# A change to a kernel

A Trainium2 kernel in raw Bass. Each change is traced through the code before it is run; then its result is given, and at the end why.

## The inputs

From the reference program:

~~~python
D_MODEL = 1024
BATCH = 1
SEQ = 2048
DEPTH = 1
ATTN_HEADS = 8
KV_HEADS = 2
Q_PER_KV = ATTN_HEADS // KV_HEADS
HEAD_DIM = 64
D_ATTN = ATTN_HEADS * HEAD_DIM
D_KV = KV_HEADS * HEAD_DIM
WINDOW = 128
BLOCK = 128
NUM_BUCKETS = 32
MAX_DISTANCE = 128
D_SSM = 512
SSM_GROUP = 16
N_SSM_GROUPS = D_SSM // SSM_GROUP
SSM_STATE = 64
N_DIRS = 2
N_BRANCHES = 2
EPS = 1e-6
NEG_INF = -1e30
D_IN = D_ATTN + 2 * D_KV + D_ATTN + 2 * D_SSM + N_BRANCHES * D_MODEL
SPLITS = (D_ATTN,
          D_ATTN + D_KV,
          D_ATTN + 2 * D_KV,
          2 * D_ATTN + 2 * D_KV,
          2 * D_ATTN + 2 * D_KV + D_SSM,
          2 * D_ATTN + 2 * D_KV + 2 * D_SSM)
D_MIX = D_MODEL
ATTN_HEADS_2 = 4
QK_NOPE_DIM = 128
QK_ROPE_DIM = 64
QK_HEAD_DIM = QK_NOPE_DIM + QK_ROPE_DIM
V_HEAD_DIM = 128
ATTN_WIDTH = ATTN_HEADS_2 * V_HEAD_DIM
Q_LORA_RANK = 256
KV_LORA_RANK = 128
ROPE_THETA = 10000.0
Q_BLOCK = 128
LRU_WIDTH = D_MIX - ATTN_WIDTH
LRU_HEADS = 4
CONV_WIDTH = 4
LRU_C = 8.0
def setup_inputs(seed=0):
    out = dict(first_inputs(seed))
    for name, value in second_inputs(seed + 1).items():
        if name != "x":
            out[name + "_2"] = value
    return out
def setup_inputs(seed=0):
    import zlib
    import numpy as np
    out = dict(_drawn_inputs(seed))
    spreads = {}
    factors = {'norm_gain': 5.748,
     'b_gate': 8.0,
     'attn_sink': 8.0,
     'ssm_a_re': 64.0,
     'ssm_a_im': 2.793,
     'ssm_log_dt': 2.903,
     'ssm_b_re': 3.746,
     'ssm_b_im': 3.616,
     'ssm_c_re': 3.399,
     'ssm_c_im': 3.391,
     'b_glu': 8.0,
     'norm1_g_2': 3.147,
     'q_a_norm_2': 7.001,
     'kv_a_norm_2': 4.613,
     'q_norm_2': 8.0,
     'k_norm_2': 8.0,
     'lru_ba_2': 28.549,
     'lru_bx_2': 20.953,
     'attn_out_norm_2': 11.848,
     'lru_out_norm_2': 11.089,
     'b_router_group_2': 17.292,
     'b_router_expert_2': 20.927,
     'conv_b_2': 2.756,
     'norm2_g_2': 4.729}
    for name, (base, spread) in spreads.items():
        noise = np.random.default_rng([zlib.crc32(name.encode()), seed]).standard_normal(out[name].shape)
        drawn = base * np.exp(spread * noise) if base else spread * noise
        out[name] = __import__('jax').numpy.asarray(drawn.astype(out[name].dtype))
    for name, factor in factors.items():
        out[name] = (out[name] * factor).astype(out[name].dtype)
    return out
~~~

## The kernel

This version passes the check below. Parts that the changes do not touch are left out, as marked.

~~~python
from contextlib import ExitStack
import numpy as np
import concourse.bass as bass
from concourse import mybir
F32 = mybir.dt.float32
I32 = mybir.dt.int32
U32 = mybir.dt.uint32
ALU = mybir.AluOpType
ACT = mybir.ActivationFunctionType
AX = mybir.AxisListType
ADD, SUB, MUL, MAX, MIN = ALU.add, ALU.subtract, ALU.mult, ALU.max, ALU.min
BYP = ALU.bypass
S, D, EPS = 2048, 1024, 1e-6
NT = S // 128
G = 32
NBLK = 63
TWO_PI = 6.283185307179586
MAGIC = 12582912.0
# ... lines 19 to 24 stand in the diff
        self.sems, self.count, self.value, self.emits = {}, {}, {}, False
    def sem(self, name):
        if name not in self.sems:
            self.sems[name] = self.ctx.enter_context(self.nc.semaphore("s_" + name))
        return self.sems[name]
    def inc(self, name, *event, by=1):
        self.count[name] = self.count.get(name, 0) + by
        if event:
            self.value[(name,) + event] = self.count[name]
        return self.sem(name), by
    def dma(self, name, *event):
        return self.inc(name, *event, by=16)
    def at(self, name, *event):
        if any(isinstance(x, int) and x < 0 for x in event):
            return self.sem(name), 0
        return self.sem(name), self.value[(name,) + event] if self.emits else 0
# ... lines 41 to 55 left out
        self.do, self.seen = engine, {}
    def wait_ge(self, sem, value):
        if value > self.seen.get(sem.name, 0):
            self.seen[sem.name] = value
            self.do.wait_ge(sem, value)
def build(nc, T, out):
    ctx = ExitStack()
    with ctx:
        K = Counts(nc, ctx)
        inc, dma, at, last = K.inc, K.dma, K.at, K.last
        arena = ctx.enter_context(nc.sbuf_tensor("arena", [128, 207 * 256], F32))
        pst = ctx.enter_context(nc.psum_tensor("pst", [128, 8, 512], F32))
        def reg(kb, *shape):
            o = int(round(kb * 256))
            n = 1
            for x in shape:
                n *= x
            assert o + n <= 207 * 256, (kb, shape)
            v = arena[:, o:o + n]
            if len(shape) == 2:
                v = v.rearrange("p (a b) -> p a b", a=shape[0])
            if len(shape) == 3:
                v = v.rearrange("p (a b c) -> p a b c", a=shape[0], b=shape[1])
            return v
        def dram(name, shape):
            return nc.dram_tensor(name, shape, F32, kind="Internal").ap()
        x2d = dram("x2d", [NT, 128, 1024])
        zad = dram("zad", [4, 128, S])
        biasd = dram("biasd", [128, 8, 384])
        zsd = dram("zsd", [4, 128, S])
        sgd = dram("sgd", [16, 128, S])
# ... lines 87 to 93 stand in the diff
            return pst[:, i, 0:n]
        def bc(a, dim, shape):
            return a.unsqueeze(dim).to_broadcast(shape)
# ... lines 97 to 99 left out
        def mm(t, o, pairs):
            for i, (l, r) in enumerate(pairs):
                x = t.do.matmul(o, l, r, start=(i == 0), stop=(i == len(pairs) - 1))
            return x
        def trs(t, pairs):
            for o, i in pairs:
                x = t.do.transpose(o, i, ident[0:i.shape[0], 0:i.shape[0]])
            return x
        def acopy(a, o, i, scale=None, bias=None):
            if scale is None and bias is None:
                return a.do.activation(o, i, ACT.Copy)
            return a.do.activation(o, i, ACT.Identity, bias=0.0 if bias is None else bias,
                                   scale=1.0 if scale is None else scale)
        def vcopy(v, o, i, scale=None, bias=None):
            if scale is None and bias is None:
                return v.do.tensor_copy(o, i)
            if bias is None:
                return v.do.tensor_scalar(o, i, scale, None, MUL)
            return v.do.tensor_scalar(o, i, 1.0 if scale is None else scale, bias, MUL, ADD)
        def tt(v, s, o, a, b, op, *event):
            own(v, s).tensor_tensor(o, a, b, op).then_inc(*inc(s, *event))
        def ts(v, s, o, a, s1, s2, o1, o2, *event):
            own(v, s).tensor_scalar(o, a, s1, s2, o1, o2).then_inc(*inc(s, *event))
# ... lines 123 to 126 left out
        SM = 192
        ident = reg(SM, 128)
# ... lines 129 to 132 left out
        small = reg(SM + 2, 512)
# ... lines 134 to 149 left out
        WS = [reg(128, 4096), reg(144, 4096)]
# ... lines 151 to 203 left out
        Ug = reg(64, G, 256)
        Ust = reg(96, 2, 32, 128)
        def sp_u(s):
            s.do.dma_start(WS[0], T["w_u"]).then_inc(*dma("ld_w0", "w_u"))
        def te_u(t):
            w3 = WS[0].rearrange("p (k n) -> p k n", k=8)
# ... lines 210 to 255 left out
        def sp_bias(s):
# ... lines 257 to 263 left out
            src = bass.AP(tensor=bd.tensor, offset=0, ap=[[1, 128], [512, 8], [1, 384]])
# ... lines 265 to 296 left out
        r8 = reg(168.5, 64)
        sgn = reg(168.75, 4)
        dcol = reg(168.875, 32)
# ... lines 300 to 406 left out
        PARTS = ["g0", "g1", "g2", "g3", "zs", "za"]
        WSRC = {"za": T["w_za"], "zs": T["w_zg"][0], "g0": T["w_zg"][1], "g1": T["w_zg"][2], "g2": T["w_zg"][3],
                "g3": T["w_zg"][4]}
        PSLOT = [1, 0, 1, 0, 1, 0]
        def pj_stage(n):
            return reg(96 + 2 * (n % 4), 512) if n < PRE2 else reg(164.5 + 2 * (n % 2), 512)
        def pj_stored(n):
            return at(f"st_pg{n % 4}" if n < PRE2 else f"st_sg{n % 2}", "pj", n)
        def pj_weights(k):
            return at("ld_wac" if k else "ld_w1", "pj", k)
        def pj_free(n):
            return at("proj_ac", "tile", n) if n < 64 else at("pjz_ve", "tile", n)
        def sp_proj_first(s):
            s.do.dma_start(WS[1], WSRC["g0"]).then_inc(*dma("ld_w1", "pj", 0))
        def te_proj(t, n):
# ... lines 422 to 424 left out
            w3 = WS[PSLOT[k]].rearrange("p (k n) -> p k n", k=8)
# ... lines 426 to 429 left out
        def ac_proj(a, n):
# ... lines 431 to 437 left out
            else:
                if n >= PRE2 + 2:
                    a.wait_ge(*pj_stored(n - 2))
                ready_prep(a)
            a.wait_ge(*at("proj_pe", "tile", n))
            if PARTS[k][0] == "z":
                a.do.activation(o, bank(b), ACT.Tanh, scale=0.5).then_inc(*inc("proj_ac", "tile", n))
                dst = (zad if PARTS[k] == "za" else zsd)[m][:, u * 512:(u + 1) * 512]
                ready = at("pjz_ve", "tile", n)
            else:
# ... lines 448 to 452 left out
                a.do.activation(o, o, ACT.Copy, scale=0.5, bias=0.5).then_inc(*inc("proj_ac", "half", n))
                dst = sgd[gi][:, u * 512:(u + 1) * 512]
                ready = at("proj_ac", "half", n)
            if n < PRE2:
                a.wait_ge(*ready)
                a.do.dma_start(dst, o).then_inc(*dma(f"st_pg{n % 4}", "pj", n))
# ... lines 459 to 461 left out
        def ve_proj(v, n):
            if n < 64:
                return
            b, o = 5 + n % 3, pj_stage(n)
            v.wait_ge(*at("proj_ac", "tile", n))
            v.do.tensor_scalar(o, o, 0.5, 0.5, MUL, ADD).then_inc(*inc("pjz_ve"))
            tt(v, "pjz_ve", o, o, bank(b), MUL, "tile", n)
        def sp_proj(s, n):
# ... lines 470 to 473 left out
            if n < 64:
                dst = sgd[k * 4 + m][:, u * 512:(u + 1) * 512]
                s.wait_ge(*at("proj_ac", "half", n))
            else:
                dst = (zad if PARTS[k] == "za" else zsd)[m][:, u * 512:(u + 1) * 512]
                s.wait_ge(*at("pjz_ve", "tile", n))
# ... lines 480 to 493 stand in the diff
                e.wait_ge(*at(f"st_rg{r}", "rot", q2))
        def ready_prep(e):
            e.wait_ge(*at("mat_ve", "QA", 7))
            e.wait_ge(*at("u_pe", "Ug", 30))
            pw_stored(e, 7)
        def sp_mat(s):
            for q4 in range(8):
                s.wait_ge(*at("prm_ve", "turns"))
                pw_stored(s, q4 - 1)
                s.do.dma_start(BC.rearrange("p a b c -> p (a b c)"), T["bc"][q4]).then_inc(*dma("ld_bc", "bc", q4))
# ... lines 504 to 514 stand in the diff
            for q4 in range(8):
                c8_ = slice(8 * q4, 8 * q4 + 8)
                B1, B2, C1, C2 = (BC[:, k, :, :] for k in range(4))
                v.wait_ge(*at("ld_bc", "bc", q4))
                v.wait_ge(*at("ld_sgn", "dcol"))
                ts(v, q, B2, B2, sgn[:, 1:2], None, MUL, BYP)
# ... lines 521 to 527 stand in the diff
                tt(v, q, b1, b1, x2, ADD)
                tt(v, q, b2, B2, cr, MUL)
                tt(v, q, x2, B1, ci, MUL)
                tt(v, q, b2, b2, x2, SUB)
                for d in range(2):
                    cl = slice(8 * q4 + d, 8 * q4 + 8, 2)
                    ld = slice(d, 8, 2)
# ... lines 535 to 547 left out
                    ar, ai = bc(ar, 3, sh_), bc(ai, 3, sh_)
                    k1, k2 = bc(C1[:, ld, :], 2, sh_), bc(C2[:, ld, :], 2, sh_)
                    x_ = tp_.rearrange("p g (k c) -> p g k c", k=9)
                    o = CAs[:, :, d * 144:(d + 1) * 144].rearrange("p g (k c) -> p g k c", k=9)
                    tt(v, q, x_, ai, k2, MUL)
                    tt(v, q, o, ar, k1, MUL)
                    tt(v, q, o, o, x_, ADD)
                    o = QAs[:, :, d * 144:(d + 1) * 144].rearrange("p g (k c) -> p g k c", k=9)
# ... lines 556 to 561 stand in the diff
            for q2 in range(16):
                cl = slice(4 * q2, 4 * q2 + 4)
# ... lines 564 to 566 left out
                for j in range(8):
                    n = 1 << j
                    uc = bc(Uj[:, 0, j, cl], 2, [128, 4, n])
                    us = bc(Uj[:, 1, j, cl], 2, [128, 4, n])
# ... lines 571 to 573 left out
                    tt(p, q, x_, s_, us, MUL)
# ... lines 575 to 577 left out
                    tt(p, q, so, c_, us, MUL)
                    tt(p, q, so, so, x_, ADD, *(["rot", q2] if j == 7 else []))
                dst = rotd[2 * q2:2 * q2 + 2].rearrange("g p (r n) -> r p g n", r=2)
                p.wait_ge(*at(q, "rot", q2))
# ... lines 582 to 706 stand in the diff
                acc += (16 * len(PARTS) - PRE2) / (4 * G + 1)
                now = []
# ... lines 709 to 713 left out
                made.append(now)
            made[-1] += range(n, 16 * len(PARTS))
# ... lines 716 to 851 stand in the diff
        qT = reg(96, 4, S)
        kT = reg(160, S)
        V = reg(168, 16, 128)
        def qkv_evac(n):
            return at("qkv_ve" if n % 2 else "qkv_ac", "tile", n)
        def qkv_done(e):
            e.wait_ge(*qkv_evac(22))
            e.wait_ge(*qkv_evac(23))
        def sp_qkv(s):
            s.wait_ge(*at("proj_pe", "tile", 95))
            s.do.dma_start(WS[0], T["w_q"]).then_inc(*dma("ld_w0", "w_q"))
            s.wait_ge(*at("glu_pe", "glu", 15))
            s.do.dma_start(WS[1][:, 0:2048], T["w_kv"]).then_inc(*dma("ld_w1", "w_kv"))
            sp_mod(s)
            s.wait_ge(*at("st_bias", "bias"))
            s.do.dma_start(bias, biasd).then_inc(*dma("ld_bias", "bias"))
        def qkv_bank_free(n):
            if n < 3:
# ... lines 870 to 876 stand in the diff
            wq = WS[0].rearrange("p (k n) -> p k n", k=8)
            wkv_ = WS[1][:, 0:2048].rearrange("p (k n) -> p k n", k=8)
            t.wait_ge(*at("ld_w0", "w_q"))
            for n in range(24):
                m, u = n // 4, n % 4
                us = slice(u * 512, (u + 1) * 512)
# ... lines 883 to 904 left out
        def ac_qkv(a):
            ac_mod(a)
            glu_done(a)
            for n in range(0, 24, 2):
# ... lines 909 to 912 left out
                acopy(a, o, i, scale=scale).then_inc(*inc("qkv_ac", "tile", n))
# ... lines 914 to 991 left out
        bias = reg(176, 8, 384)
# ... lines 993 to 1003 left out
        def col4(j):
            return slice(j % 4 * 4, j % 4 * 4 + 4)
        def head(j, a, kv):
            return 2 * kv + a, 4 * kv + 2 * (j % 2) + a
        def PT_evac(x):
            return at("win_ve" if x % 2 else "win_ac", "PT", x)
        def te_win_score(t, j, a):
            n = j // 2
# ... lines 1012 to 1018 stand in the diff
                                kT[rows, k0 * 128:k1 * 128], start=True, stop=True)
            x.then_inc(*inc("win_pe", "score", j, a))
        def ve_win_score(v, j, a):
# ... lines 1022 to 1025 left out
            v.wait_ge(*at("ld_bias", "bias"))
            v.wait_ge(*at("bias_ve", "nsk"))
            v.wait_ge(*at("win_pe", "PT", TURN[j - 3] - 1) if j >= 4 else at("mod_ve", "mod"))
            for kv in range(2):
                x, h = head(j, a, kv)
                c = j % 4 * 4 + x
                v.do.tensor_tensor_reduce(Pb[j % 4][:, x, 0:nk], bank(2 * a + kv)[:, 0:nk], bias[:, h, c0:c0 + nk],
                                          1.0, nsk[:, h:h + 1], ADD, MIN, mx[:, c:c + 1]
                                          ).then_inc(*inc("win_ve", "P", j, a, kv))
        def ac_win_score(a_, j, a):
            k0, k1 = keys(j)
            for kv in range(2):
# ... lines 1038 to 1040 left out
                a_.wait_ge(*at("win_ve", "P", j, a, kv))
                a_.do.activation(p, p, ACT.Exp, bias=mx[:, c:c + 1], scale=-1.0, accum_out=rs[:, c:c + 1]
                                 ).then_inc(*inc("win_ac", "P", j, a, kv))
        def ve_win_sink(v, j):
            h0 = 2 * (j % 2)
            v.wait_ge(*at("win_ve", "P", j, 1, 1))
            v.wait_ge(*at("win_po", "P", j - 4))
            v.do.tensor_tensor(es[:, col4(j)].rearrange("p (k a) -> p k a", k=2),
                               mx[:, col4(j)].rearrange("p (k a) -> p k a", k=2),
                               nsk.rearrange("p (k m) -> p k m", k=2)[:, :, h0:h0 + 2], SUB
                               ).then_inc(*inc("win_ve", "es", j))
        def ac_win_sink(a, j):
            a.wait_ge(*at("win_ve", "es", j))
            a.do.activation(es[:, col4(j)], es[:, col4(j)], ACT.Exp).then_inc(*inc("win_ac", "es", j))
        def ve_win_sum(v, j):
            v.wait_ge(*at("win_ac", "es", j))
            tt(v, "win_ve", es[:, col4(j)], es[:, col4(j)], rs[:, col4(j)], ADD)
            own(v, "win_ve").reciprocal(es[:, col4(j)], es[:, col4(j)]).then_inc(*inc("win_ve", "recip", j))
# ... lines 1059 to 1101 left out
                s.wait_ge(*at("win_ve", "O", 8 * (g - 1) - 1) if g >= 2 else at("qkv_pe", "tile", 23))
# ... lines 1103 to 1162 left out
        def win_done(e):
            e.wait_ge(*at("win_ve", "O", JOBS - 1))
            e.wait_ge(*at("win_ve", "O", JOBS - 2))
# ... lines 1166 to 1171 left out
        BW = [reg(128, 8, 128), reg(132, 8, 128)]
        def gate_stored(e, d):
            for n in range(4 * d, 4 * d + 4):
                e.wait_ge(*pj_stored(n))
        def sp_br(s):
            win_done(s)
            for d in range(8):
                i = d % 2
                s.wait_ge(*at("br_pe", "ssm", d - 2, 3))
                s.do.dma_start(BW[i].rearrange("p a b -> p (a b)"), T["w_br"][d]).then_inc(*dma(f"ld_w{i}", "w_br", d))
# ... lines 1182 to 1186 left out
        def br_bank_free(b):
# ... lines 1188 to 1191 left out
            return at("win_ve", "O", JOBS - 2 + b - 6)
        def te_br(t):
            win_done(t)
            for d in range(8):
                t.wait_ge(*at(f"ld_w{d % 2}", "w_br", d))
                for u in range(4):
                    us = slice(u * 512, (u + 1) * 512)
                    t.wait_ge(*(at("br_ve", "m1", d - 1, u) if d else br_bank_free(2 * u)))
# ... lines 1200 to 1206 stand in the diff
            for d in range(8):
                for u in range(4):
                    us = slice(u * 512, (u + 1) * 512)
                    v.wait_ge(*at("br_pe", "attn", d, u))
                    v.wait_ge(*at(f"ld_sga{d % 2}", "sg", d))
                    tt(v, "br_ve", m1, bank(2 * u), sga[d % 2][:, us], MUL, "m1", d, u)
                    v.wait_ge(*at("br_pe", "ssm", d, u))
# ... lines 1214 to 1217 left out
        def br_done(e):
            e.wait_ge(*at("br_ve", "sum", 7, 3))
            e.wait_ge(*at("br_pe", "ssm", 7, 3))
# ... lines 1221 to 1231 left out
        def sp_out(s):
# ... lines 1233 to 1236 left out
            for i in range(NT + 1):
                if i < NT:
# ... lines 1239 to 1242 left out
                    s.wait_ge(*at("out_ve", "x2", i))
                    s.do.dma_start(x2d[i], x1[i % 2]).then_inc(*dma(f"st_x2{i % 2}", "x2", i))
# ... lines 1245 to 1747 left out
        def ac_qk_squares(a, i):
            q, c0 = "qk_ac", 8 * (i % 2)
            a.wait_ge(*at("qk_ve", "k", i))
            for h in range(8):
                n = 192 if h < 4 else 128
                src = (qt if h < 4 else kt)[:, 4 * (i % 2) + h % 4, :]
# ... lines 1754 to 1879 left out
        def ve_mla_score(v, n):
            r, c = SCORES[n]
            i, w = MROWS[r][1], score_width(n)
            two = pst[:, 2 * (n % 2):2 * (n % 2) + 2, :]
# ... lines 1884 to 1899 left out
        def ac_mla_score(a, n):
# ... lines 1901 to 1905 left out
            for x in range(2):
                a.wait_ge(*ring_free(n, x))
                a.do.activation(ring(n, x)[:, 0:w], bank(2 * (n % 2) + x)[:, 0:w], ACT.Exp,
                                bias=mn[:, r % 4, x, c:c + 1], scale=-1.0, accum_out=ls4[:, r % 4, x, c:c + 1]
# ... lines 1910 to 2308 left out
        WX = [reg(64, 6144), reg(128, 6144), reg(0, 6144)]
# ... lines 2310 to 2335 left out
        def ac_moe_turn(a, b):
            a.wait_ge(*at("moe_pe", "up", b - 2))
            for hb in range(2):
                a.wait_ge(*at("moe_pe", "turn", b, hb))
                for u in range(4):
                    k = 4 * hb + u
                    acopy(a, xT[b % 2][:, k, :], bank(hb)[:, u * 128:(u + 1) * 128], scale=modc[:, 24 + k:25 + k],
                          bias=modc[:, 16 + k:17 + k]
                          ).then_inc(*inc("moe_ac", *(["xT", b, hb] if u == 3 else [])))
        def te_moe_up(t, b):
            w3 = WX[b % 3][:, 0:4096].rearrange("p (k n) -> p k n", k=8)
# ... lines 2347 to 2363 left out
        def te_moe_down(t, b):
# ... lines 2365 to 2368 left out
            w3 = WX[b % 3][:, 4096:6144].rearrange("p (k n) -> p k n", k=2)
# ... lines 2370 to 2441 left out
            y_stored(s, TAILS[0] - 1)
        def tensor(t):
            te_norm(t)
# ... lines 2445 to 2450 stand in the diff
            te_win(t)
            te_br(t)
            te_out(t)
# ... lines 2454 to 2475 left out
            guarded(v, ve_moe_run)
        def scalar(a):
            ac_norm(a)
# ... lines 2479 to 2484 stand in the diff
            ac_win(a)
            ac_out(a)
            ac_ll(a)
# ... lines 2488 to 2526 left out
        def _(e):
            tensor(Lane(e))
        @block.vector
        def _(e):
            vector(Lane(e))
        @block.scalar
        def _(e):
            scalar(Lane(e))
        @block.gpsimd
        def _(e):
            gpsimd(Lane(e))
        @block.sync
        def _(e):
            sync(Lane(e))
def lay(x, norm_gain, w_in, b_gate, attn_sink, rel_bias_table, ssm_a_re, ssm_a_im, ssm_log_dt, ssm_b_re, ssm_b_im,
# ... lines 2542 to 2578 left out
    two = lambda a: np.concatenate([a, a], 0)
# ... lines 2580 to 2583 left out
    o["dcol"] = np.tile(ssm_d[0].reshape(G, 16).T, (8, 1))
# ... lines 2585 to 2630 left out
def kernel(**inputs):
# ... lines 2632 to 2635 left out
    T = {k[3:]: nc.dram_tensor(k, v.shape, mybir.dt.from_np(v.dtype), kind="ExternalInput").ap()
# ... lines 2637 to 2641 left out
~~~

## The check

Each version is built for the chip and then run in the instruction-level simulator with its race detector on. The run must end, and the outputs must be finite and agree with the reference within bounds. A version can fail by a data race, a semaphore race, a deadlock, NaN or inf, wrong values, a read of memory that it has not written, or a refusal by the build. The simulator fills memory that was never written with NaN and refuses most reads of bytes that still belong to an earlier tile.

## Change 1, to the kernel above

~~~diff
--- before.py
+++ after.py
@@ -19,6 +19,7 @@
 BIG = 1e30
 PRE, PRE2 = 64, 32
 TAILS = [48, 51, 54]
+LAG_AT = [0, 2, 6, 12, 17, 22, 27]
 class Counts:
     def __init__(self, nc, ctx):
         self.nc, self.ctx = nc, ctx
@@ -87,7 +88,9 @@
         lrd = dram("lrd", [4, 128, S])
         h2d = dram("h2d", [S + 128, D])
         bd = dram("bd", [8, 512])
-        pwd = dram("pwd", [G, 128, 864])
+        pwd = dram("pwd", [G, 128, 832])
+        hkd = dram("hkd", [G, 16, 240])
+        ytd = dram("ytd", [G, 128, 256])
         rotd = dram("rotd", [G, 128, 1024])
         rtf = dram("rtf", [8192, 2])
         def bank(i, n=512):
@@ -480,14 +483,17 @@
             s.do.dma_start(dst, pj_stage(n)).then_inc(*dma(f"st_sg{n % 2}", "pj", n))
         BC = reg(173.5, 4, 8, 16)
         BAs = reg(175.5, 4, 256)
-        CAs = reg(179.5, 4, 288)
-        QAs = reg(184, 4, 288)
-        tp_ = reg(188.5, 4, 144)
-        Bb = small[:, 64:448].rearrange("p (r a b) -> p r a b", r=3, a=8)
+        CA2 = [reg(104, 4, 288), reg(180, 4, 288)]
+        QAs = reg(184.5, 4, 288)
+        tp_ = reg(189, 4, 144)
+        b1s = [reg(191.25, 8, 16), small[:, 64:192].rearrange("p (a b) -> p a b", a=8)]
+        Bb = small[:, 192:448].rearrange("p (r a b) -> p r a b", r=2, a=8)
+        Hs = [reg(120 + 4 * i, 4, 240)[0:16] for i in range(2)]
+        dd = small[:, 448:512].rearrange("p (g c) -> p g c", g=4)[0:16]
         Ec, Es = reg(196, 4, 256), reg(200, 4, 256)
         etmp = reg(205, 4, 128)
         def pw_stored(e, q4):
-            for k in range(4):
+            for k in range(3):
                 e.wait_ge(*at(f"st_pw{k}", "pw", q4))
         def rot_stored(e, q2):
             for r in range(2):
@@ -504,11 +510,40 @@
                 dst = pwd[4 * q4:4 * q4 + 4]
                 s.wait_ge(*at("mat_ve", "QA", q4))
                 s.do.dma_start(dst[:, :, 0:256].rearrange("g p n -> p g n"), BAs).then_inc(*dma("st_pw0", "pw", q4))
-                s.do.dma_start(dst[:, :, 256:544].rearrange("g p n -> p g n"), CAs).then_inc(*dma("st_pw1", "pw", q4))
+                s.do.dma_start(dst[:, :, 256:544].rearrange("g p n -> p g n"), CA2[q4 % 2]
+                               ).then_inc(*dma("st_pw1", "pw", q4))
                 s.do.dma_start(dst[:, :, 544:832].rearrange("g p n -> p g n"), QAs).then_inc(*dma("st_pw2", "pw", q4))
-                s.do.dma_start(dst[:, :, 832:864].rearrange("g p n -> p g n"),
-                               Bb[:, 0, :, :].rearrange("p (g d) c -> p g (d c)", g=4)
-                               ).then_inc(*dma("st_pw3", "pw", q4))
+                if q4:
+                    sp_lag(s, q4 - 1)
+        def sp_lag(s, q4):
+            s.wait_ge(*at("lag_ve", "H", q4))
+            s.do.dma_start(hkd[4 * q4:4 * q4 + 4].rearrange("g c n -> c g n"), Hs[q4 % 2]
+                           ).then_inc(*dma("st_hk", "H", q4))
+        def te_lag(t, q4):
+            CAs, b1 = CA2[q4 % 2], b1s[q4 % 2]
+            t.wait_ge(*at("mat_ve", "QA", q4))
+            t.wait_ge(*(at("lag_ac", "H", q4 - 1) if q4 else at("u_ac", "Ug", 30)))
+            t.wait_ge(*at("lag_ve", "H", q4 - 1))
+            for g in range(4):
+                for d in range(2):
+                    x = t.do.matmul(bank(d)[0:16, g * 128:(g + 1) * 128], b1[:, 2 * g + d, :],
+                                    CAs[:, g, 160 * d:160 * d + 128], start=True, stop=True)
+            x.then_inc(*inc("lag_pe", "H", q4))
+        def ac_lag(a, q4):
+            o = Hs[q4 % 2]
+            two = [bank(d)[0:16, :].rearrange("p (g n) -> p g n", g=4) for d in range(2)]
+            a.wait_ge(*at("lag_pe", "H", q4))
+            a.wait_ge(*at("u_pe", "Ug", 30))
+            a.wait_ge(*at("st_hk", "H", q4 - 2))
+            a.do.activation(o[:, :, 112:240], two[0], ACT.Copy).then_inc(*inc("lag_ac"))
+            a.do.activation(o[:, :, 0:112], two[1][:, :, 0:112], ACT.Copy).then_inc(*inc("lag_ac", "H", q4))
+        def ve_lag(v, q4):
+            q, o = "lag_ve", Hs[q4 % 2][:, :, 112:128]
+            v.wait_ge(*at("ld_sgn", "dcol"))
+            tt(v, q, dd, bc(ident[0:16, 0:16], 1, [16, 4, 16]), bc(dcol[0:16, 4 * q4:4 * q4 + 4], 2, [16, 4, 16]), MUL)
+            v.wait_ge(*at("lag_ac", "H", q4))
+            tt(v, q, o, o, bank(1)[0:16, :].rearrange("p (g n) -> p g n", g=4)[:, :, 112:128], ADD)
+            tt(v, q, o, o, dd, ADD, "H", q4)
         def ve_mat(v):
             q = "mat_ve"
             v.wait_ge(*at("prm_ve", "turns"))
@@ -521,7 +556,8 @@
                 ts(v, q, C1, C1, sgn[:, 0:1], None, MUL, BYP)
                 ts(v, q, C2, C2, -1.0, None, MUL, BYP)
                 cr, ci = bc(coef[:, 0, c8_], 2, [128, 8, 16]), bc(coef[:, 1, c8_], 2, [128, 8, 16])
-                b1, b2, x2 = Bb[:, 0, :, :], Bb[:, 1, :, :], Bb[:, 2, :, :]
+                CAs, b1, b2, x2 = CA2[q4 % 2], b1s[q4 % 2], Bb[:, 0, :, :], Bb[:, 1, :, :]
+                v.wait_ge(*at("lag_pe", "H", q4 - 2))
                 pw_stored(v, q4 - 1)
                 tt(v, q, b1, B1, cr, MUL)
                 tt(v, q, x2, B2, ci, MUL)
@@ -556,6 +592,8 @@
                     tt(v, q, x_, ai, k1, MUL)
                     tt(v, q, o, ar, k2, MUL)
                     tt(v, q, o, o, x_, SUB, *(["QA", q4] if d == 1 else []))
+                if q4:
+                    ve_lag(v, q4 - 1)
         def po_rot(p):
             q = "rot_po"
             p.wait_ge(*at("prm_ve", "turns"))
@@ -582,125 +620,116 @@
                 for r in range(2):
                     p.do.dma_start(dst[r], (Ec, Es)[r].rearrange("p (g d) n -> p g (d n)", g=2)
                                    ).then_inc(*dma(f"st_rg{r}", "rot", q2))
-        PWb = [reg(173.5 + 3.5 * i, 864) for i in range(2)]
+        PWb = [reg(173.5, 832), reg(176.75, 832), reg(184.5, 832)]
         RTb = [reg(104 + 4 * i, 2, 2, 256) for i in range(2)]
-        Bpad = [reg(160 + 2 * i, 2, 240) for i in range(2)]
-        BPT = [reg(113 + 2 * i, 2, 256) for i in range(2)]
-        v1, v2, Wst = (([reg(o_ + i, 256) for i in range(2)]) for o_ in (181, 183, 185))
-        Gs = reg(187, 2, 2, 260)
-        Ms = [reg(112 + 0.5 * i, 128) for i in range(2)]
-        Yst = [reg(117, 16, 128)] + [reg(64 + 8 * m, 16, 128) for m in range(3)]
+        BPT = [reg(112 + i, 2, 128) for i in range(2)]
+        vr = [reg(114 + 2 * i, 512) for i in range(2)]
+        v1, v2 = reg(118, 512), reg(120, 512)
+        Wst = reg(122, 2, 256)
+        Yb = [reg(124 + i, 256) for i in range(4)]
+        Gs = reg(187.75, 2, 2, 260)
+        Mq = [reg(160 + 2 * i, 4, 128) for i in range(2)]
+        yT = [reg(96, 8, 256)] + [reg(64 + 8 * m, 8, 256) for m in range(3)]
         def pw_views(g):
-            p = PWb[g % 2]
+            p = PWb[g % 3]
             return (p[:, 0:256].rearrange("p (d n) -> p d n", d=2), p[:, 256:544].rearrange("p (d n) -> p d n", d=2),
                     p[:, 544:832].rearrange("p (d n) -> p d n", d=2))
-        def sp_s5_load(s, g):
-            i = g % 2
-            if g < 2:
+        def sp_s5_pw(s, g):
+            if g < 3:
                 ready_prep(s)
-            s.wait_ge(*at("s5_pe", "y", g - 2))
-            pw_stored(s, g // 4)
-            s.do.dma_start(PWb[i], pwd[g]).then_inc(*dma(f"ld_lp{i}"))
-            s.wait_ge(*at("s5_ve", "pad", i))
-            s.do.dma_start(Bpad[i][:, :, 112:128], pwd[g][:, 832:864].rearrange("p (d c) -> p d c", d=2)
-                           ).then_inc(*dma(f"ld_lp{i}", "b", g))
+            s.wait_ge(*at("s5_pe", "y", g - 3))
+            s.do.dma_start(PWb[g % 3], pwd[g]).then_inc(*dma(f"ld_lp{g % 3}", "pw", g))
+        def sp_s5_rot(s, g):
             s.wait_ge(*at("s5_ve", "G", g - 2))
             rot_stored(s, g // 2)
-            s.do.dma_start(RTb[i].rearrange("p a b c -> p (a b c)"), rotd[g]).then_inc(*dma(f"ld_lr{i}", "rot", g))
+            s.do.dma_start(RTb[g % 2].rearrange("p a b c -> p (a b c)"), rotd[g]
+                           ).then_inc(*dma(f"ld_lr{g % 2}", "rot", g))
+        def sp_s5_blocks(s, q4):
+            s.wait_ge(*at("s5_pe", "y", 4 * q4 - 5))
+            s.wait_ge(*at("st_hk", "H", q4))
+            for k in range(8):
+                src = bass.AP(tensor=hkd.tensor, offset=4 * q4 * 3840 + 112 - 16 * k, ap=[[240, 16], [3840, 4], [1, 128]])
+                s.do.dma_start(Mq[q4 % 2][16 * k:16 * k + 16], src).then_inc(*dma(f"ld_m{q4 % 2}", "M", q4))
         def te_s5_first(t, g):
-            i = g % 2
-            BA, CA, _ = pw_views(g)
-            t.wait_ge(*at(f"ld_lp{i}", "b", g))
-            t.wait_ge(*(at("s5_ve", "M", g - 1) if g else at("u_ac", "Ug", 24)))
-            for s in range(8):
-                t.do.matmul(bank(0)[:, 16 * s:128], Bpad[i][:, 0, 112 - 16 * s:240 - 16 * s],
-                            CA[:, 0, 0:128 - 16 * s], start=(s == 0), stop=False)
-            for s in range(8):
-                x = t.do.matmul(bank(0)[:, 0:16 * (s + 1)], Bpad[i][:, 1, 112 - 16 * s:240 - 16 * s],
-                                CA[:, 1, 128 - 16 * s:144], start=False, stop=(s == 7))
-            x.then_inc(*inc("s5_pe", "M", g))
-            t.wait_ge(*(at("s5_ac", "bp", g - 1) if g else at("u_ac", "Ug", 26)))
+            BA, _, _ = pw_views(g)
+            t.wait_ge(*at(f"ld_lp{g % 3}", "pw", g))
+            t.wait_ge(*(at("s5_ac", "bp", g - 1) if g else at("lag_ac", "H", 7)))
+            t.wait_ge(*at("lag_ve", "H", 7))
             trs(t, [(bank(1)[:, d * 128:(d + 1) * 128], BA[:, d, :]) for d in range(2)]
                 ).then_inc(*inc("s5_pe", "BA", g))
-        def ve_s5_pad(v):
+        def ve_s5_start(v):
             ready_prep(v)
-            for i in range(2):
-                v.do.memset(Bpad[i], 0.0).then_inc(*inc("s5_ve", "pad", i))
             v.do.memset(Gs, 0.0).then_inc(*inc("s5_ve", "G0"))
-        def ve_s5_first(v, g):
-            v.wait_ge(*at("s5_pe", "M", g))
-            v.wait_ge(*at("s5_pe", "y", g - 2))
-            v.wait_ge(*at("ld_sgn", "dcol"))
-            v.do.scalar_tensor_tensor(out=Ms[g % 2], in0=ident, scalar=dcol[:, g:g + 1], in1=bank(0)[:, 0:128],
-                                      op0=MUL, op1=ADD).then_inc(*inc("s5_ve", "M", g))
+            ve_lag(v, 7)
         def ac_s5_first(a, g):
-            pv = bank(1)[:, 0:256].rearrange("p (d x) -> p d x", d=2)
-            o = BPT[g % 2]
             if g == 0:
                 ready_prep(a)
             a.wait_ge(*at("s5_pe", "BA", g))
-            a.wait_ge(*at("s5_pe", "v", g - 2, 1))
-            a.do.activation(o[:, :, 0:128], pv, ACT.Copy).then_inc(*inc("s5_ac"))
-            a.do.activation(o[:, :, 128:192], pv[:, :, 64:128], ACT.Copy).then_inc(*inc("s5_ac"))
-            a.do.activation(o[:, :, 192:256], pv[:, :, 0:64], ACT.Copy, scale=-1.0).then_inc(*inc("s5_ac", "bp", g))
+            a.wait_ge(*at("s5_pe", "v", g - 2))
+            acopy(a, BPT[g % 2].rearrange("p d n -> p (d n)"), bank(1)[:, 0:256]).then_inc(*inc("s5_ac", "bp", g))
         def te_s5_states(t, g):
-            i = g % 2
             t.wait_ge(*at("s5_ac", "bp", g))
+            t.wait_ge(*(at("s5_ve", "v1", g - 2) if g >= 2 else at("u_ac", "Ug", 28 + 2 * g)))
+            t.wait_ge(*at("s5_ac", "vr", g - 2))
             for d in range(2):
                 u_ = Ug[:, g, :] if d == 0 else Ug[:, g, ::-1]
-                t.wait_ge(*(at("s5_ve", "v2", g - 1, d) if g else at("u_ac", "Ug", 28 + 2 * d)))
-                t.do.matmul(bank(2 + d)[:, 0:256], BPT[i][:, d, 0:128], u_, start=True, stop=True)
-                t.do.matmul(bank(2 + d)[:, 256:512], BPT[i][:, d, 128:256], u_, start=True, stop=True
-                            ).then_inc(*inc("s5_pe", "v", g, d))
+                x = t.do.matmul(bank(2 + g % 2)[:, 256 * d:256 * d + 256], BPT[g % 2][:, d, :], u_, start=True, stop=True)
+            x.then_inc(*inc("s5_pe", "v", g))
+        def ac_s5_turned(a, g):
+            a.wait_ge(*at("s5_pe", "v", g))
+            a.wait_ge(*at("s5_ve", "v2", g - 2))
+            a.do.activation(vr[g % 2][0:64, :], bank(2 + g % 2)[64:128, :], ACT.Copy).then_inc(*inc("s5_ac"))
+            a.do.activation(vr[g % 2][64:128, :], bank(2 + g % 2)[0:64, :], ACT.Copy, scale=-1.0
+                            ).then_inc(*inc("s5_ac", "vr", g))
         def ve_s5_states(v, g):
-            i = g % 2
-            e = RTb[i]
-            v.wait_ge(*at(f"ld_lr{i}", "rot", g))
+            q, e = "s5_ve", RTb[g % 2]
+            flat = lambda x: x.rearrange("p a b -> p (a b)")
+            v.wait_ge(*at(f"ld_lr{g % 2}", "rot", g))
+            v.wait_ge(*at("s5_pe", "v", g))
+            v.wait_ge(*at(q, "G", g - 1))
+            v.do.tensor_tensor(v1, bank(2 + g % 2), flat(e[:, 0, :, :]), MUL).then_inc(*inc(q, "v1", g))
+            v.wait_ge(*at("s5_ac", "vr", g))
+            v.do.tensor_tensor(v2, vr[g % 2], flat(e[:, 1, :, :]), MUL).then_inc(*inc(q, "v2", g))
+            tt(v, q, v1, v1, v2, ADD, "v", g)
+            v.wait_ge(*at(q, "v", g))
             for d in range(2):
-                v.wait_ge(*at("s5_pe", "v", g, d))
-                v.do.tensor_tensor(v1[d], bank(2 + d)[:, 0:256], e[:, 0, d, :], MUL).then_inc(*inc("s5_ve"))
+                v.do.tensor_tensor_scan(Wst[:, d, :], r8[:, 2 * g + d:2 * g + d + 1].to_broadcast([128, 256]),
+                                        v1[:, 256 * d:256 * d + 256], 0.0, MUL, ADD).then_inc(*inc(q, "w", g, d))
+        def ve_s5_gates(v, g):
+            q, e = "s5_ve", RTb[g % 2]
+            v.wait_ge(*at("s5_pe", "y", g - 1))
+            v.wait_ge(*at(q, "G0"))
+            v.wait_ge(*at(q, "w", g, 1))
             for d in range(2):
-                v.do.tensor_tensor(v2[d], bank(2 + d)[:, 256:512], e[:, 1, d, :], MUL
-                                   ).then_inc(*inc("s5_ve", "v2", g, d))
-            for d in range(2):
-                v.wait_ge(*at("s5_ve", "v2", g, d))
-                v.do.tensor_tensor(v1[d], v1[d], v2[d], ADD).then_inc(*inc("s5_ve", "v", g, d))
-            for d in range(2):
-                v.wait_ge(*at("s5_ve", "v", g, d))
-                v.do.tensor_tensor_scan(Wst[d], r8[:, 2 * g + d:2 * g + d + 1].to_broadcast([128, 256]), v1[d], 0.0,
-                                        MUL, ADD).then_inc(*inc("s5_ve", "w", g, d))
-            v.wait_ge(*at("s5_pe", "y", g - 1))
-            v.wait_ge(*at("s5_ve", "G0"))
-            for d in range(2):
-                v.wait_ge(*at("s5_ve", "w", g, d))
-                for r in range(2):
-                    o = Gs[:, r, 0, 1:257] if d == 0 else Gs[:, r, 1, 255::-1]
-                    v.do.tensor_tensor(o, Wst[d], e[:, r, d, :], MUL
-                                       ).then_inc(*inc("s5_ve", *(["G", g] if d and r else [])))
+                o = Gs[:, :, 0, 1:257] if d == 0 else Gs[:, :, 1, 255::-1]
+                v.do.tensor_tensor(o, bc(Wst[:, d, :], 1, [128, 2, 256]), e[:, :, d, :], MUL
+                                   ).then_inc(*inc(q, *(["G", g] if d else [])))
+        def y_bank(g):
+            return bank(0 if g % 2 else 4, 256)
         def te_s5_out(t, g):
-            i = g % 2
             _, CA, QA = pw_views(g)
-            t.wait_ge(*at("s5_ve", "M", g))
+            t.wait_ge(*at(f"ld_m{g // 4 % 2}", "M", g // 4))
             t.wait_ge(*at("s5_ve", "G", g))
-            t.wait_ge(*(at("s5_ac", "Y", g - 1) if g else at("u_ac", "Ust", 12)))
-            for h in range(2):
-                o = bank(4)[:, h * 128:(h + 1) * 128]
-                t.do.matmul(o, Ug[:, g, h * 128:(h + 1) * 128], Ms[i], start=True, stop=False)
-                for d, lo in ((0, 16), (1, 0)):
-                    for r, A_ in enumerate((CA, QA)):
-                        x = t.do.matmul(o, Gs[:, r, d, h * 128 + d:h * 128 + d + 128], A_[:, d, lo:lo + 128],
-                                        start=False, stop=(d == 1 and r == 1))
-            x.then_inc(*inc("s5_pe", "y", g))
+            t.wait_ge(*(at("s5_ac", "Y", g - 2) if g >= 2 else at("u_ac", "Ust", 12)))
+            mm(t, y_bank(g), [(Mq[g // 4 % 2][:, g % 4, :], Ug[:, g, :])] +
+               [(A_[:, d, lo:lo + 128], Gs[:, r, d, d:d + 256])
+                for d, lo in ((0, 16), (1, 0)) for r, A_ in enumerate((CA, QA))]).then_inc(*inc("s5_pe", "y", g))
         def ac_s5_out(a, g):
             a.wait_ge(*at("s5_pe", "y", g))
-            m, c = g // 8, g % 8 * 16
-            acopy(a, Yst[m][:, :, c:c + 16], bank(4)[:, 0:256].rearrange("p (x c) -> p x c", x=16)
-                  ).then_inc(*inc("s5_ac", "Y", g))
-            if g % 8 == 7:
-                a.wait_ge(*at("s5_ac", "Y", g))
-                for h in range(2):
-                    y = Yst[m][:, 8 * h:8 * h + 8, :]
-                    a.do.activation(y, y, ACT.Gelu_apprx_tanh).then_inc(*inc("s5_ac", "gelu", m, h))
+            a.wait_ge(*at(f"st_y{g % 4}", "y", g - 4))
+            a.do.activation(Yb[g % 4], y_bank(g), ACT.Gelu_apprx_tanh).then_inc(*inc("s5_ac", "Y", g))
+        def sp_s5_out(s, g):
+            s.wait_ge(*at("s5_ac", "Y", g))
+            s.do.dma_start(ytd[g], Yb[g % 4]).then_inc(*dma(f"st_y{g % 4}", "y", g))
+        def sp_s5_channels(s, g):
+            m, p = g // 8, g % 8 * 16
+            if g < 0:
+                return
+            s.wait_ge(*at(f"st_y{g % 4}", "y", g))
+            s.wait_ge(*at("s5_pe", "y", 8 * m - 1))
+            for n in range(PRE2 - 4, PRE2):
+                s.wait_ge(*pj_stored(n))
+            s.do.dma_start(yT[m][p:p + 16], ytd[g].rearrange("(t c) n -> c t n", t=8)).then_inc(*dma("ld_yT", "yT", g))
         def late_tiles():
             made, acc, n = [], 0.0, PRE2
             for _ in range(4 * G + 1):
@@ -716,136 +745,135 @@
             return made
         LATE = late_tiles()
         def te_s5(t):
+            te_lag(t, 7)
             te_s5_first(t, 0)
             for n in LATE[0]:
                 te_proj(t, n)
+            te_s5_states(t, 0)
             for g in range(G):
-                te_s5_states(t, g)
-                for n in LATE[4 * g + 1]:
+                if g + 1 < G:
+                    te_s5_first(t, g + 1)
+                for n in LATE[4 * g + 1] + LATE[4 * g + 2]:
                     te_proj(t, n)
                 if g + 1 < G:
-                    te_s5_first(t, g + 1)
-                for n in LATE[4 * g + 2] + LATE[4 * g + 3]:
+                    te_s5_states(t, g + 1)
+                for n in LATE[4 * g + 3]:
                     te_proj(t, n)
                 te_s5_out(t, g)
                 for n in LATE[4 * g + 4]:
                     te_proj(t, n)
         def ve_s5(v):
-            ve_s5_pad(v)
-            ve_s5_first(v, 0)
+            ve_s5_start(v)
             for n in LATE[0]:
                 ve_proj(v, n)
+            ve_s5_states(v, 0)
+            ve_s5_gates(v, 0)
             for g in range(G):
-                ve_s5_states(v, g)
-                for n in LATE[4 * g + 1]:
+                for n in LATE[4 * g + 1] + LATE[4 * g + 2]:
                     ve_proj(v, n)
                 if g + 1 < G:
-                    ve_s5_first(v, g + 1)
-                for n in LATE[4 * g + 2] + LATE[4 * g + 3] + LATE[4 * g + 4]:
+                    ve_s5_states(v, g + 1)
+                for n in LATE[4 * g + 3]:
+                    ve_proj(v, n)
+                if g + 1 < G:
+                    ve_s5_gates(v, g + 1)
+                for n in LATE[4 * g + 4]:
                     ve_proj(v, n)
         def ac_s5(a):
+            ac_lag(a, 7)
             ac_s5_first(a, 0)
             for n in LATE[0]:
                 ac_proj(a, n)
+            ac_s5_turned(a, 0)
             for g in range(G):
-                for n in LATE[4 * g + 1]:
+                if g + 1 < G:
+                    ac_s5_first(a, g + 1)
+                for n in LATE[4 * g + 1] + LATE[4 * g + 2]:
                     ac_proj(a, n)
                 if g + 1 < G:
-                    ac_s5_first(a, g + 1)
-                for n in LATE[4 * g + 2] + LATE[4 * g + 3]:
+                    ac_s5_turned(a, g + 1)
+                for n in LATE[4 * g + 3]:
                     ac_proj(a, n)
                 ac_s5_out(a, g)
                 for n in LATE[4 * g + 4]:
                     ac_proj(a, n)
         def sp_s5(s):
-            sp_s5_load(s, 0)
-            sp_s5_load(s, 1)
+            for g in range(3):
+                sp_s5_pw(s, g)
+                if g < 2:
+                    sp_s5_rot(s, g)
+            sp_lag(s, 7)
+            sp_s5_blocks(s, 0)
             for n in LATE[0]:
                 sp_proj(s, n)
             for g in range(G):
+                if g % 4 == 0 and g + 4 < G:
+                    sp_s5_blocks(s, g // 4 + 1)
                 for n in LATE[4 * g + 1] + LATE[4 * g + 2] + LATE[4 * g + 3]:
                     sp_proj(s, n)
                 if g + 2 < G:
-                    sp_s5_load(s, g + 2)
+                    sp_s5_rot(s, g + 2)
+                if g + 3 < G:
+                    sp_s5_pw(s, g + 3)
+                sp_s5_out(s, g)
+                sp_s5_channels(s, g - 1)
                 for n in LATE[4 * g + 4]:
                     sp_proj(s, n)
+            sp_s5_channels(s, G - 1)
         stg = [reg(164.5, 512), reg(166.5, 512)]
-        yT = reg(96, 4, S)
-        ssmT = reg(64, 4, S)
+        tnh = [reg(104 + 2 * i, 512) for i in range(4)]
+        ssmT = [reg(88, 8, 256)] + yT[1:]
         bgl = cols[:, 80:88]
-        def yT_evac(n):
-            return at("glu_ve" if n % 2 else "glu_ac", "yT", n)
-        def yT_all(e):
-            e.wait_ge(*yT_evac(14))
-            e.wait_ge(*yT_evac(15))
+        def by_token(x, u):
+            return x[:, :, 64 * u:64 * u + 64].rearrange("p t n -> p n t")
+        def in_chunks(x):
+            return x.rearrange("p (n t) -> p n t", t=8)
         def sp_glu(s):
             s.do.dma_start(bgl[:, 0:4], T["b_gluc"]).then_inc(*dma("ld_bgc", "bgl"))
             s.wait_ge(*at("proj_pe", "tile", 79))
             s.do.dma_start(WS[1][:, 0:2048], T["w_glu"]).then_inc(*dma("ld_w1", "w_glu"))
             for n in range(16):
-                m, us = n // 4, slice(n % 4 * 512, n % 4 * 512 + 512)
-                s.wait_ge(*pj_stored(64 + n))
+                m, us = n % 4, slice(n // 4 * 512, n // 4 * 512 + 512)
+                s.wait_ge(*pj_stored(64 + 4 * m + n // 4))
                 s.wait_ge(*(at("glu_ve", "ssm", n - 2) if n >= 2 else pj_stored(94 + n)))
                 s.do.dma_start(stg[n % 2], zsd[m][:, us]).then_inc(*dma(f"ld_z{n % 2}", "zs", n))
         def ac_glu(a):
-            for n in range(PRE2 - 4, PRE2):
-                a.wait_ge(*pj_stored(n))
-            for n in range(0, 16, 2):
-                m, h, s = n // 4, n // 2 % 2, n % 2 * 4
-                a.wait_ge(*at("glu_pe", "yT", n))
-                dst = yT[:, m, h * 1024:(h + 1) * 1024].rearrange("p (n t) -> p t n", t=8)[:, s:s + 4, :]
-                acopy(a, dst, bank(n % 4).rearrange("p (t n) -> p t n", t=4)).then_inc(*inc("glu_ac", "yT", n))
             a.wait_ge(*at("glu_ve", "bgl"))
-            yT_all(a)
             for n in range(16):
-                m, u = n // 4, n % 4
+                m = n % 4
                 a.wait_ge(*at("glu_pe", "glu", n))
-                a.do.activation(ssmT[:, m, u * 512:(u + 1) * 512], bank(4 + u), ACT.Tanh, scale=0.5,
-                                bias=bgl[:, m:m + 1]).then_inc(*inc("glu_ac", "tanh", n))
+                a.wait_ge(*at("glu_ve", "ssm", n - 4))
+                a.do.activation(tnh[m], bank(4 + m), ACT.Tanh, scale=0.5, bias=bgl[:, m:m + 1]
+                                ).then_inc(*inc("glu_ac", "tanh", n))
         def te_glu(t):
-            for n in range(16):
-                m, h, s = n // 4, n // 2 % 2, n % 2 * 4
-                t.wait_ge(*at("s5_ac", "gelu", m, h))
-                if n < 4:
-                    t.wait_ge(*(at("s5_ve", "M", G - 1), at("s5_ac", "bp", G - 1), at("s5_ve", "v2", G - 1, 0),
-                                at("s5_ve", "v2", G - 1, 1))[n])
-                else:
-                    t.wait_ge(*yT_evac(n - 4))
-                trs(t, [(bank(n % 4)[:, u * 128:(u + 1) * 128],
-                         Yst[m][:, 8 * h + s + u, :]) for u in range(4)]).then_inc(*inc("glu_pe", "yT", n))
             w3 = WS[1][:, 0:2048].rearrange("p (k n) -> p k n", k=4)
             t.wait_ge(*at("ld_w1", "w_glu"))
-            yT_all(t)
+            t.wait_ge(*at("ld_yT", "yT", G - 1))
             for n in range(16):
-                m, u = n // 4, n % 4
+                u, m = n // 4, n % 4
                 if n >= 4:
                     t.wait_ge(*at("glu_ac", "tanh", n - 4))
-                elif u == 0:
-                    t.wait_ge(*at("s5_ac", "Y", G - 1))
+                elif m == 0:
+                    t.wait_ge(*at("s5_ac", "Y", G - 2))
                 else:
-                    t.wait_ge(*pj_free(92 + u))
-                mm(t, bank(4 + u), [(w3[:, k, m * 128:(m + 1) * 128], yT[:, k, u * 512:(u + 1) * 512])
-                                    for k in range(4)]).then_inc(*inc("glu_pe", "glu", n))
+                    t.wait_ge(*pj_free(92 + m))
+                mm(t, in_chunks(bank(4 + m)), [(w3[:, k, m * 128:(m + 1) * 128], by_token(yT[k], u)) for k in range(4)]
+                   ).then_inc(*inc("glu_pe", "glu", n))
         def ve_glu(v):
+            q = "glu_ve"
             v.wait_ge(*at("s5_pe", "y", G - 1))
-            for n in range(PRE2 - 4, PRE2):
-                v.wait_ge(*pj_stored(n))
-            for n in range(1, 16, 2):
-                m, h, s = n // 4, n // 2 % 2, n % 2 * 4
-                v.wait_ge(*at("glu_pe", "yT", n))
-                dst = yT[:, m, h * 1024:(h + 1) * 1024].rearrange("p (n t) -> p t n", t=8)[:, s:s + 4, :]
-                vcopy(v, dst, bank(n % 4).rearrange("p (t n) -> p t n", t=4)).then_inc(*inc("glu_ve", "yT", n))
             v.wait_ge(*at("ld_bgc", "bgl"))
-            ts(v, "glu_ve", bgl[:, 0:4], bgl[:, 0:4], 0.5, None, MUL, BYP, "bgl")
+            ts(v, q, bgl[:, 0:4], bgl[:, 0:4], 0.5, None, MUL, BYP, "bgl")
             for n in range(16):
-                m, us = n // 4, slice(n % 4 * 512, n % 4 * 512 + 512)
-                o = ssmT[:, m, us]
+                u, m = n // 4, n % 4
+                o = tnh[m]
                 v.wait_ge(*at("glu_ac", "tanh", n))
-                v.do.tensor_scalar(o, o, 0.5, 0.5, MUL, ADD).then_inc(*inc("glu_ve"))
-                yT_all(v)
-                tt(v, "glu_ve", o, o, yT[:, m, us], MUL)
+                v.do.tensor_scalar(o, o, 0.5, 0.5, MUL, ADD).then_inc(*inc(q))
                 v.wait_ge(*at(f"ld_z{n % 2}", "zs", n))
-                tt(v, "glu_ve", o, o, stg[n % 2], MUL, "ssm", n)
+                tt(v, q, o, o, stg[n % 2], MUL)
+                v.wait_ge(*at("ld_yT", "yT", G - 1))
+                v.wait_ge(*at("glu_pe", "glu", 4 * u + 3))
+                tt(v, q, by_token(ssmT[m], u), in_chunks(o), by_token(yT[m], u), MUL, "ssm", n)
         def glu_done(e):
             e.wait_ge(*at("glu_pe", "glu", 15))
             e.wait_ge(*at("glu_ve", "ssm", 15))
@@ -870,7 +898,7 @@
                 return at("glu_ac", "tanh", 12 + n)
             if n < 16:
                 return qkv_evac(n - 3)
-            return yT_evac(n - 4) if n < 20 else qkv_evac((14, 15, 13, 20)[n - 20])
+            return at("glu_ve", "ssm", 15) if n < 20 else qkv_evac((14, 15, 13, 20)[n - 20])
         def qkv_bank(n):
             return bank(n - 16) if 16 <= n < 20 else bank(4 + n % 3)
         def te_qkv(t):
@@ -1012,7 +1040,7 @@
             k0, k1 = keys(j)
             m = 2 * (j % 2) + a
             qkv_done(t)
-            t.wait_ge(*(at("win_ve", "P", j - 1, a, 1) if j else yT_evac(15)))
+            t.wait_ge(*(at("win_ve", "P", j - 1, a, 1) if j else qkv_evac(23)))
             for kv in range(2):
                 rows = slice(kv * 64, kv * 64 + 64)
                 x = t.do.matmul(bank(2 * a + kv)[:, 0:(k1 - k0) * 128], qT[rows, m, n * 128:(n + 1) * 128],
@@ -1200,7 +1228,7 @@
                     mm(t, bank(2 * u), [(BW[d % 2][:, k, :], attnT[:, k, us]) for k in range(4)]
                        ).then_inc(*inc("br_pe", "attn", d, u))
                     t.wait_ge(*(at("br_ve", "m2", d - 1, u) if d else br_bank_free(2 * u + 1)))
-                    mm(t, bank(2 * u + 1), [(BW[d % 2][:, 4 + k, :], ssmT[:, k, us]) for k in range(4)]
+                    mm(t, in_chunks(bank(2 * u + 1)), [(BW[d % 2][:, 4 + k, :], by_token(ssmT[k], u)) for k in range(4)]
                        ).then_inc(*inc("br_pe", "ssm", d, u))
         def ve_br(v):
             win_done(v)
@@ -2445,6 +2473,8 @@
             te_u(t)
             for n in range(PRE2):
                 te_proj(t, n)
+                if n in LAG_AT:
+                    te_lag(t, LAG_AT.index(n))
             te_s5(t)
             te_glu(t)
             te_qkv(t)
@@ -2479,6 +2509,8 @@
             ac_u(a)
             for n in range(PRE2):
                 ac_proj(a, n)
+                if n in LAG_AT:
+                    ac_lag(a, LAG_AT.index(n))
             ac_s5(a)
             ac_glu(a)
             ac_qkv(a)
~~~

### Trace

1. The diff, hunk by hunk.
- `LAG_AT` holds seven proj indices for lag steps 0..6.
- DRAM: `pwd` shrinks to 832 columns; `hkd` and `ytd` are new.
- Prep buffers: `CA2` at 104 and 180, `QAs` 184.5, `tp_` 189, `b1s` at 191.25 and in `small`, `Hs` at 120 and 124, `dd` in `small[448:512]`.
- Stores: `pw_stored` counts three; `sp_lag`, `te_lag`, `ac_lag`, `ve_lag` are new, with semaphores `st_hk`, `lag_pe`, `lag_ac`, `lag_ve` and banks 0 and 1.
- `ve_mat` uses `CA2[q4 % 2]` and `b1s[q4 % 2]`, and calls `ve_lag(q4 - 1)`.
- S5: three `PWb`, turned states through ACT (`vr`), banks 2 and 3 alternate by group, y banks 4 and 0, `Yb` stored through `ytd` to `yT`.
- GLU: PE transposes removed; `tnh`, `by_token`, `in_chunks`; branch matmuls read `ssmT[k]` by token; two waits replaced.

2. Values of the lag block. Old row block s received forward `CA[0:128-16s]` at output blocks t>=s, hence lag t-s, and backward block 8-(s-t) for t<=s. New backward operand starts at 160 = 144+16, so its block j is old block j+1, and the required j is 7-(s-t). `Hs` holds forward in 112:240 and backward j=0..6 in 0:112, with j=7 added into 112:128. The index is thus 7+t-s. The load `offset=... + 112 - 16 * k` begins at block 7-k, which agrees for k=0, 3 and 7. The group stride 3840 = 16*240. `dd` adds the diagonal to block 7, where s=t. Values close.

3. Prep space. `CA2[1]` 180..184.5, `QAs` 184.5..189, `tp_` 189..191.25, `b1s[0]` 191.25..191.75, below `SM`=192. `small` splits 64:192, 192:448, 448:512. They fit. Other users of `small[448:512]` are left out.

4. S5 space. `PWb` 173.5..176.75, 176.75..180, 184.5..187.75; `Gs` is 4160 bytes, 187.75..191.8125. Does `Gs` destroy `b1s[0]` while PE needs it for lag 6? Vector ran `ve_lag(6)`, which waits `lag_ac H 6`, itself behind `lag_pe H 6`. That closes it. `RTb` at 104..112 covers `CA2[0]`; sync ran `sp_lag(6)` waiting `lag_ve H 6`, also after PE. `CA2[1]` is still needed by lag 7, and no new S5 buffer lies in 180..184.5.

5. `CA2[0]` at 104 also lies in `Ust`, 96..128. Printed `ve_mat` waits `prm_ve turns`, `ld_bc` and `ld_sgn` before its first work; an explicit `u_pe Ug 30` wait is absent there. Lines 535 to 547 and the earlier parameter code are left out, so this stays possible, not shown.

6. `st_hk`. Lag q4 in `ac_lag` waits H q4-2. For q4=2 the wait is 16, for slot 0. `te_lag(2)` waits `lag_ve H 1`, after which sync may issue H 1. Before issuing H 1, sync waited `lag_ve H 1`, `mat_ve QA 2` and the pw chain, never `st_hk H 0` itself. Whether H 0 and H 1 can be in flight on one counter, so that 16 is a mixture, is left open here. The Trainium skill's DMA page warns that two in-flight DMAs sharing a semaphore can fill each other's count. This is a possible semaphore race.

7. `Hs` reuse. `v2` at 120..122 overlays `Hs[0]` (H 6), and `Yb[0]` at 124 overlays `Hs[1]` (H 7). `ac_s5_out(0)` waits `s5_pe y 0` and `st_y0` at -4, which is zero. `y 0` waits M 0, whose loads wait only `st_hk H 0`. H 7 is issued before those loads on the sync queue, but no completion semaphore for it is met. Same-ring read order could cover it because both transfers span 16 partitions; no printed wait does. Possible fault.

8. State matmuls and their readers. For g=0 PE writes bank 2 in two halves and increments `v 0`. Vector does:
`v.wait_ge(*at("s5_pe", "v", g))`, then `v.do.tensor_tensor(v1, bank(2 + g % 2), ...)`.
ACT does:
`a.wait_ge(*at("s5_pe", "v", g))`, then `activation(vr[g % 2][0:64, :], bank(2 + g % 2)[64:128, :], ...)` and the other half.
Is either held behind the other? Vector's `G -1` wait is zero and `ld_lr0` concerns rot. ACT's other wait is `v2 -2`, zero. Vector waits `vr` only after issuing the `v1` multiply. ACT never waits `v1 g`. The two reads of bank 2, all four quadrants, are released by the same increment.

9. The same at g=5: bank 3. Vector waits `v 5` and `G 4`; ACT waits `v 5` and `v2 3`. Nothing orders `v1 5` against the two turned copies. At g=31 bank 3 repeats it. The old code had vector alone read banks 2 and 3, with PE building the turned half, so the pairing is new. The PSUM page of the Trainium skill counts ACT reads against DVE reads in one bank and quadrant as a collision, with wrong data for the readers. This suspicion remains open in the code.

10. PE reuse of those banks. `te_s5_states(g)` waits `v1 g-2` and `vr g-2`, so both readers are finished. For g=0 and 1, `Ug 28` and `Ug 30` guard banks 2 and 3. The `vr` slots wait `v2 g-2`. `v1` is rewritten after `G g-1`, behind the scans. Closed.

11. Lag bank sharing: ACT copies banks 0 and 1, then vector reads bank 1 after `lag_ac H q4`, and PE waits `lag_ve H q4-1`. Ordered. y banks: g=1 uses bank 0 after `lag_ac H 7`; later groups wait `Y g-2`. Closed.

12. Tail. `yT[1]` at 64..72 covers Ug 0..7 and waits `y 7`; m=2 and m=3 wait 15 and 23. `ssmT[0]` at 88..96 is written after `y 31`. Row order (t c) in `ytd` gives yT[c,t,n], and `by_token` pairs with `in_chunks` as 8n+t. In-place `ssmT[1..3]` waits `glu 4u+3`, the last reader of that u. `ld_yT` is waited only at its final count. Closed.

13. Deadlock look. `te_lag(k)` needs `QA k` and `lag_ve H k-1`; vector reaches `ve_lag(k-1)` after `QA k`, and needs `lag_ac k-1`, already queued on ACT. Sync issues H k-1 after the pw stores of k, which vector awaits only at k+1. Lag 7 follows the same chain at the start of S5. No cycle appears.

14. Ranking. The shared `st_hk` count comes earliest but is only a doubt; the overlays of steps 5 and 7 may be covered by unseen waits or ring order. The strongest finding is the unordered ACT and Vector access to one PSUM bank, released by one increment in every group. The forecast is a bank conflict reported as a race; a semaphore race is the runner-up.

Verdict before the run: it fails with a data race (chance of passing: 30 in 100).

### Result

The version failed with a data race.

~~~text
RaceCondition: Single-core race (core 0)
WRITE(arena) without proper synchronization with prior op WRITE(arena) which is Activation instruction #40, but this WRITE is only synchronized with Activation instructions through #39.
Prior Instruction I-16906 : ACT Activation wait:S[s_u_pe]>=5 out=[dt.float32@arena_set+24640:[[52992, 128], [128, 32], [1, 16]]] in=[dt.float32@pst_set+2048:[[4096, 128], [1, 512]], 0, 1, 0] func=ActivationFunctionType.Copy  update:S[s_u_ac]++1
Current Instruction I-9241 : DVE TensorTensor wait:S[s_mat_ve]>=13 out=[dt.float32@arena_set+26624:[[52992, 128], [288, 4], [1, 144]]] in=[dt.float32@arena_set+40960:[[52992, 128], [18, 4], [1, 9], [0, 16]], dt.float32@arena_set+44672:[[52992, 128], [32, 4], [0, 9], [1, 16]]] op=AluOpType.mult  update:S[s_mat_ve]++1
~~~

## Trying a fix

Step 5 found it: I-16906 writes `Ust` from 24640; I-9241 writes `CA2[0]` at 26624 = 104 × 256, inside 96..128. Vector needs `u_pe Ug 30`, after the last `Ust` reader, likely ordering its writers. Steps 6 and 7 leave doubts about the `Hs` stores; two `st_hk` waits would settle those.

~~~diff
--- before.py
+++ after.py
@@ -518,4 +518,5 @@
         def sp_lag(s, q4):
             s.wait_ge(*at("lag_ve", "H", q4))
+            s.wait_ge(*at("st_hk", "H", q4 - 1))
             s.do.dma_start(hkd[4 * q4:4 * q4 + 4].rearrange("g c n -> c g n"), Hs[q4 % 2]
                            ).then_inc(*dma("st_hk", "H", q4))
@@ -559,4 +560,5 @@
                 CAs, b1, b2, x2 = CA2[q4 % 2], b1s[q4 % 2], Bb[:, 0, :, :], Bb[:, 1, :, :]
                 v.wait_ge(*at("lag_pe", "H", q4 - 2))
+                v.wait_ge(*at("u_pe", "Ug", 30))
                 pw_stored(v, q4 - 1)
                 tt(v, q, b1, B1, cr, MUL)
@@ -679,4 +681,5 @@
             a.wait_ge(*at("s5_pe", "v", g))
             a.wait_ge(*at("s5_ve", "v2", g - 2))
+            a.wait_ge(*at("st_hk", "H", 7))
             a.do.activation(vr[g % 2][0:64, :], bank(2 + g % 2)[64:128, :], ACT.Copy).then_inc(*inc("s5_ac"))
             a.do.activation(vr[g % 2][64:128, :], bank(2 + g % 2)[0:64, :], ACT.Copy, scale=-1.0
~~~

PE reaches `Ug 30` before any `te_lag`, so the wait should close no cycle. Each `Hs` store now starts after the previous full count, and `vr 0` comes after `H 7`, ahead of `v2` and `Yb[0]`. Left-out users of `small[448:512]` or of 190.75..191.75 could still conflict, and the two readers of banks 2 and 3 stay unordered. A pass is somewhat more likely than not. Chance of passing: 64 in 100.

The patched version failed with a data race.

~~~text
PsumBankConflict: PSUM bank conflict (core 0): Activation READ(pst) and the earlier DVE READ(pst) both use PSUM bank 2, partitions 64-95, and nothing orders them: the earlier instruction is DVE instruction #584 and engine Activation is only synchronized with DVE instructions through #583. Two engines may not access one 2048-byte PSUM bank within the same 32-partition quadrant at the same time, reads included and whether or not their bytes overlap (here partitions 0-127 on DVE and 64-127 on Activation): the bank is one single-ported RAM per partition and the hardware does not arbitrate. On trn2 the NEFF runs to completion and NRT reports TRAINIUM_NC_ERROR_TYPE_PSUM_COLLISION (NRT_EXEC_COMPLETED_WITH_ERR, code 1004), a colliding read can return corrupted data and a colliding Activation or DVE write is mostly dropped; measured for every pairing of a PE write, an Activation read or write and a DVE read or write in one block, clean across quadrants and across banks. Order the two with a semaphore wait, or put them on different banks. (neuron-cc's scheduler fences such pairs, in a pass con
~~~

### A second try, on top of the first

The run shows that the first race is gone and that a second fault, hidden behind it, now appears: the one of steps 8 and 9, which the first patch left alone. The message is cut at its end. Its earlier instruction, DVE #584, reads bank 2 on partitions 0-127; Activation reads 64-127 and is synchronized only through #583. In `ac_s5_turned` the first copy reads `bank(2 + g % 2)[64:128, :]` after `s5_pe v g`, the increment that also releases the `v1` multiply in `ve_s5_states`. Change 1 added that second reader. The repair has to order the two reads in every group. ACT waiting for `v1 g` does so, and `v1 g` follows `v g`, so the PE wait is subsumed. Making `v1` wait for `vr g` would also serve.

~~~diff
--- before.py
+++ after.py
@@ -679,5 +679,5 @@
             x.then_inc(*inc("s5_pe", "v", g))
         def ac_s5_turned(a, g):
-            a.wait_ge(*at("s5_pe", "v", g))
+            a.wait_ge(*at("s5_ve", "v1", g))
             a.wait_ge(*at("s5_ve", "v2", g - 2))
             a.wait_ge(*at("st_hk", "H", 7))
~~~

Both ACT copies then follow the only vector read of that bank, and PE already waits for `v1 g-2` and `vr g-2` before rewriting it. The `v1` multiply never waits for `vr` of its own group, and the projection tiles and `G g-1` it needs come earlier in ACT's order, so no cycle appears. Later code, such as the strided token views in GLU, has still to prove itself. A pass is likely. Chance of passing: 73 in 100.

The patched version passed the check.

The second run shows the `Ust` race gone; the last shows the bank conflict gone in the check, with no run on a chip. The two patches together cure both, and each `v1` multiply no longer overlaps its turned copies. That `u_pe Ug 30` covers the `Ust` writers rested on left-out lines. No run tested the two `st_hk` waits alone. "`G g-1` it needs come earlier in ACT's order" is false: Vector raises `G`.

## Why change 1 failed

The Trainium skill's overview says that engines run in parallel and synchronize only through semaphores. The old `CAs` at 179.5 did not touch `Ust`, so no wait on the u phase was needed. On a chip either write could win, spoiling `Ug` or `CAs`; how often is not run.

For PSUM two reads conflict as well, when two engines make them in one bank and 32-partition quadrant and nothing orders them. Before the change Vector alone read the S5 states in banks 2 and 3.

The trace in hindsight. The verdict was right, but the cause ranked first was not the one reported first. Step 5 named the overlap and the absent wait, then left it at "possible, not shown" over left-out lines.

Step 14 is false in "comes earliest": `st_hk` first matters at lag 2, while `CA2[0]` is written at q4 = 0. Its favourite, the ACT and DVE reads of step 8, was a real second fault: the second run reported it for bank 2. Step 9's bank 3 follows from the same lines.

Step 6's doubt was left open: in the printed lines sync never waits for `st_hk H 0` itself before H 1, but it waits `mat_ve QA 2`, which Vector raises only after `ld_bc bc 2`, a load issued after H 0 on the same queue. Step 7's overlay is likely covered, since within one ring a later packet's write follows an earlier packet's read. The patched version adds a wait for each, and no run shows that either was needed.

To carry over. When a change moves a buffer to another address, list every earlier tenant of the new range and find what orders each engine's writes there after all of that tenant's accesses, directly or through a chain of waits, even if the old address needed none. When it lets another engine access a PSUM bank, order any two engines' accesses that share a 32-partition quadrant of it, reads included.
